# A change to a kernel

A Trainium2 kernel in Tile for eight cores. Each change is traced through the code before it is run; then its result is given, and at the end why.

## The inputs

From the reference program:

~~~python
D_MODEL = 1024
BATCH = 1
SEQ = 256
DEPTH = 2
N_MEM = 256
HEAD_DIM = 64
MIX_WIDTH = 3 * D_MODEL // 4
MIX_HEADS = MIX_WIDTH // HEAD_DIM
MEM_WIDTH = D_MODEL - MIX_WIDTH
MEM_HEADS = 4
MEM_HEAD_DIM = MEM_WIDTH // MEM_HEADS
DECAY_LORA = 64
AAA_LORA = 64
GATE_LORA = 128
LORA_TOTAL = DECAY_LORA + AAA_LORA + GATE_LORA
RWKV_COLS = 3 * MIX_WIDTH + LORA_TOTAL
CHUNK = 128
GMLP_GROUPS = MIX_HEADS
D_FF = 11 * D_MODEL // 4
N_EXPERTS = 8
TOP_K = 2
N_A = (DEPTH + 1) // 2
N_B = DEPTH // 2
RMS_EPS = 1e-6
GN_EPS = 64e-5
LN_EPS = 1e-5
kernel_name = "hybrid_rwkv7_gmlp_memxattn_moe"
_drawn_inputs = setup_float32
def setup_float32(seed: int = 0) -> dict:
    key = jax.random.key(0)
    ks = iter(jax.random.split(key, 40))
    nrm = lambda shape, scale: jax.random.normal(next(ks), shape, jnp.float32) * scale
    gain = lambda shape: 1.0 + nrm(shape, 0.02)
    d = D_MODEL
    return {
        "x": nrm((BATCH, SEQ, d), 1.0),
        "mem": nrm((BATCH, N_MEM, d), 1.0),
        "mem_norm_g": gain((d,)),
        "norm1_g": gain((DEPTH, d)),
        "w_kv_mem": nrm((DEPTH, d, 2 * MEM_WIDTH), d ** -0.5),
        "w_out": nrm((DEPTH, d, d), d ** -0.5),
        "norm2_g": gain((DEPTH, d)),
        "rwkv_w_in": nrm((N_A, d, RWKV_COLS + MEM_WIDTH), d ** -0.5),
        "rwkv_mu": jax.random.uniform(next(ks), (N_A, RWKV_COLS), jnp.float32, 0.0, 1.0),
        "rwkv_w0": jax.random.uniform(next(ks), (N_A, MIX_WIDTH), jnp.float32, -5.0, -0.5),
        "rwkv_w2": nrm((N_A, DECAY_LORA, MIX_WIDTH), 0.5 * DECAY_LORA ** -0.5),
        "rwkv_a0": nrm((N_A, MIX_WIDTH), 0.1),
        "rwkv_a2": nrm((N_A, AAA_LORA, MIX_WIDTH), AAA_LORA ** -0.5),
        "rwkv_g2": nrm((N_A, GATE_LORA, MIX_WIDTH), GATE_LORA ** -0.5),
        "rwkv_k_k": 0.85 + nrm((N_A, MIX_WIDTH), 0.05),
        "rwkv_k_a": 1.0 + nrm((N_A, MIX_WIDTH), 0.05),
        "rwkv_r_k": nrm((N_A, MIX_HEADS, HEAD_DIM), 0.1),
        "rwkv_lnx_w": gain((N_A, MIX_WIDTH)),
        "rwkv_lnx_b": nrm((N_A, MIX_WIDTH), 0.02),
        "ffn_w_gu": nrm((N_A, d, 2 * D_FF), d ** -0.5),
        "ffn_w_down": nrm((N_A, D_FF, d), D_FF ** -0.5),
        "gmlp_w_in": nrm((N_B, d, 2 * MIX_WIDTH + MEM_WIDTH), d ** -0.5),
        "gmlp_v_ln_g": gain((N_B, MIX_WIDTH)),
        "gmlp_v_ln_b": nrm((N_B, MIX_WIDTH), 0.02),
        "gmlp_w_s": nrm((N_B, GMLP_GROUPS, CHUNK, CHUNK), 0.5 * CHUNK ** -0.5),
        "gmlp_b_s": 1.0 + nrm((N_B, GMLP_GROUPS, CHUNK), 0.02),
        "moe_router": nrm((N_B, d, N_EXPERTS), d ** -0.5),
        "moe_w_gu": nrm((N_B, N_EXPERTS, d, 2 * D_FF), d ** -0.5),
        "moe_w_down": nrm((N_B, N_EXPERTS, D_FF, d), D_FF ** -0.5),
        "final_norm_g": gain((d,)),
    }
def setup_float32(seed=0):
    import zlib
    import numpy as np
    out = dict(_drawn_inputs(seed))
    spreads = {}
    factors = {'mem_norm_g': 3.955,
     'gmlp_v_ln_g': 78.681,
     'gmlp_v_ln_b': 64.0,
     'final_norm_g': 25.167,
     'rwkv_lnx_w': 9.791,
     'rwkv_lnx_b': 9.857,
     'gmlp_b_s': 24.333,
     'norm2_g': 4.217}
    for name, (base, spread) in spreads.items():
        noise = np.random.default_rng([zlib.crc32(name.encode()), seed]).standard_normal(out[name].shape)
        drawn = base * np.exp(spread * noise) if base else spread * noise
        out[name] = __import__('jax').numpy.asarray(drawn.astype(out[name].dtype))
    for name, factor in factors.items():
        out[name] = (out[name] * factor).astype(out[name].dtype)
    return out
def setup_inputs():
    return {k: jnp.asarray(v).astype(jnp.bfloat16) for k, v in setup_float32(0).items()}
~~~

## The kernel

This version passes the check below. Parts that the changes do not touch are left out, as marked.

~~~python
import math
import concourse.bass as bass
from concourse import mybir
from concourse.kernels.custom_comms import mesh
A = mybir.AluOpType
AF = mybir.ActivationFunctionType
BF = mybir.dt.bfloat16
F32 = mybir.dt.float32
FR = mybir.dt.float32r
FH = mybir.dt.float16
AX = mybir.AxisListType
RG = [list(range(8))]
ALL = ("core_a", "core_b", "hbm")
CW = math.exp(-0.5)
def input_shard_spec():
    return {
        "w_out": (None, None, ALL),
        "ffn_w_down": (None, None, ALL),
        "moe_w_gu": (None, ALL, None, None),
        "moe_w_down": (None, ALL, None, None),
    }
def kernel(tc, ins, outs):
# ... lines 23 to 29 left out
    th_v = pid_v % 2
    pid_a = act.partition_id()
    rp_a = pid_a % 6
    EN = mybir.EngineType
    DI = mybir.DependencyInfo(mybir.DependencyClass.Sync, mybir.DependencyReason.DATA)
    with tc.sbuf_pool(name="sb", bufs=1) as sb, tc.psum_pool(name="pp", bufs=5) as pp, tc.manual_schedule(
        engines={EN.Activation, EN.SP}
    ):
        cur = [sb]
        cmB = tc.sbuf_pool(name="sbB", bufs=1)
        B = cmB.__enter__()
        def S(shape, dt, name, tag=None, pool=None):
            return (pool or cur[0]).tile(shape, dt, name=name, tag=tag or name)
        def P(name, dt=F32, tag="ps"):
            n = 512 if dt in (F32, FR) else 1024
            if tag == "ps":
                return pp.tile([128, n], dt, name=name, tag="ps")
            return pp.tile([128, n], dt, name=name, tag=tag, bufs=2 if tag == "pm" else 1)
        def mm(out, lhsT, rhs, start=True, stop=True):
            return pe.matmul(out, lhsT=lhsT, rhs=rhs, start=start, stop=stop, skip_group_check=True)
        def after(inst, *others):
            for o in others:
                tc.add_manual_dep(inst.ins, o.ins.name, DI, reason="pace")
            return inst
# ... lines 54 to 56 left out
        def aff(out, in_, pattern, base, cm, op, fill=0.0):
            pool.affine_select(out=out, in_=in_, pattern=pattern, base=base, channel_multiplier=cm, compare_op=op, fill=fill)
# ... lines 59 to 65 left out
        wv = S([128, 8, 2, 128], BF, "wv", pool=B)
# ... lines 67 to 69 left out
        pw = P("pw", tag="pw")
        def warm(n, *insts, w=512):
            for _ in range(n):
                i = mm(pw[:, 0:w], wrm[:, 0:128], wrm[:, 0:w])
                if insts:
                    after(i, *insts)
# ... lines 76 to 89 left out
        win45 = S([128, 8, 256], BF, "win45", pool=B)
        sp.dma_start(out=win45[:], in_=wsrc[:, :, 2304:2560])
        sp.dma_start(out=rowsA[3:5, :], in_=ins["rwkv_mu"][0, 2304:2560].rearrange("(j c) -> j c", j=2))
        win = [S([128, 8, 128], BF, "win%d" % i, tag="win%d" % i, pool=B) for i in range(3)]
# ... lines 94 to 96 left out
        def winload(j):
            sp.dma_start(out=win[j][:], in_=wsrc[:, :, bass.ds(rp * 128 + 768 * j, 128)])
        for i, nm in enumerate(["rwkv_w0", "rwkv_a0", "rwkv_k_k", "rwkv_k_a"]):
# ... lines 100 to 103 left out
        wq0 = S([128, 8, 64], BF, "wq0", pool=B)
        wk = S([128, 8, 2, 64], BF, "wk", pool=B)
# ... lines 106 to 116 left out
        for i, nm in enumerate(["rwkv_lnx_w", "rwkv_lnx_b"]):
# ... lines 118 to 121 left out
        for i, nm in enumerate(["gmlp_v_ln_g", "gmlp_v_ln_b"]):
# ... lines 123 to 146 left out
        def load_mgu(i):
            j, h = i // 2, i % 2
            sl = slice(2816 * h + 256 * j, 2816 * h + 256 * j + 256)
            t = mgu[h, j] = S([128, 8, 256], BF, "mgu%d_%d" % (h, j), tag="mg%d" % i, pool=sb)
            return sp.dma_start(out=t[:], in_=mgs[:, :, sl])
        def load_wdn():
            for r in range(8):
                sp.dma_start(out=wdn[:, r, 0:2, :], in_=dsrc[r, 0:256].rearrange("(j p) c -> p j c", p=128))
            sp.dma_start(out=wdn[0:96, :, 2, :], in_=dsrc[:, 256:352].rearrange("r p c -> p r c"))
        def load_l1():
            for j in (1, 0):
                sp.dma_start(out=gw[:, :, j, :].bitcast(BF), in_=gwsrc[:, :, bass.ds(rp * 128 + 768 * j, 128)])
            sp.dma_start(out=wq1[:].bitcast(BF), in_=gwsrc[:, :, bass.ds(hq * 64 + 1536, 64)])
            sp.dma_start(out=ws_sb[:], in_=ins["gmlp_w_s"][0].rearrange("g t s -> t g s")[:, bass.ds(rp * 2, 2), :])
            sp.dma_start(out=bs_sb[:], in_=ins["gmlp_b_s"][0, bass.ds(rp * 2, 2), :])
            sp.dma_start(out=rt_sb[:], in_=ins["moe_router"][0, bass.ds(pid * 128, 128), :])
            sp.dma_start(out=wo[:, 1], in_=wosrc[1])
# ... lines 164 to 166 left out
        def prefetch(n, *insts):
            for _ in range(n):
                if nmg[0] < lim[0]:
                    d = load_mgu(nmg[0])
                    nmg[0] += 1
                    if insts:
                        after(d, *insts)
# ... lines 174 to 184 left out
        maskA = S([128, 4, 128], BF, "maskA", pool=B)
        maskB = S([128, 4, 128], BF, "maskB", pool=B)
        bdr = S([128, 128], FR, "bdr")
# ... lines 188 to 190 left out
        rst = S([128, 256], F32, "rst", pool=B)
# ... lines 192 to 214 left out
        cols = {}
        def mkcol(nm, rows, n, tag, *deps):
            pr = P("pr" + nm, BF, tag=tag)
            after(pe.transpose(pr[:, 0:n], rows[:], ident[0:n, 0:n]), *deps)
            c = S([128, n], F32, "col" + nm, pool=sb)
            dve.tensor_copy(out=c[:], in_=pr[:, 0:n])
            return c
        colG = mkcol("G", rowsG, 16, "pm")
        colA = colB = colC = None
        def C(i):
            if i < 16:
                return colG[:, i : i + 1]
            if 48 <= i < 53:
                return colA[:, i - 48 : i - 47]
            if 53 <= i < 57:
                return colB[:, i - 53 : i - 52]
            if 57 <= i < 60:
                return colC[:, i - 22 : i - 21]
            if i < 48:
                return colC[:, i - 16 : i - 15]
            return colC[:, i - 28 : i - 27]
        c1 = S([128, 16], F32, "c1")
        D = lambda i: c1[:, i : i + 1]
        cur[0] = B
        cmF = tc.manual_schedule(engines={EN.PE, EN.DVE, EN.Pool})
        cmF.__enter__()
        nT = S([128, 8, 256], FH, "nT")
        sx = S([128, 2], F32, "sx")
        pm = S([128, 5, 256], F32, "pm")
        xjk = pm[:, 0:2, :].rearrange("p a t -> p (a t)").bitcast(BF)
        i_nt = []
        for a in range(2):
            act.activation(xjk, x_sb[:, a, :], AF.Square, accum_out=sx[:, a : a + 1])
        def xT(a, k0, kn, eng):
            px_ = P("pxt", BF)
            ts = slice(a * 128, a * 128 + 128)
            for k in range(kn):
                pe.transpose(px_[:, k * 128 : k * 128 + 128], x_sb[:, a, (k0 + k) * 128 : (k0 + k) * 128 + 128], ident[:])
            if eng is dve:
                i_nt.append(dve.tensor_mul(
                    out=nT[:, k0 : k0 + kn, ts], in0=px_[:, 0 : kn * 128].rearrange("p (k t) -> p k t", t=128),
                    in1=colG[:, k0 : k0 + kn].unsqueeze(2).to_broadcast([128, kn, 128])))
            else:
                for k in range(kn):
                    act.activation(nT[:, k0 + k, ts], px_[:, k * 128 : k * 128 + 128], AF.Copy, scale=colG[:, k0 + k : k0 + k + 1])
        onesr = S([128, 128], FR, "onesr", pool=sb)
        def rsq_cols(src, nm):
            a_ = S([128, 2], F32, nm + "a")
            dve.tensor_scalar(out=a_[:], in0=src, scalar1=1.0 / 1024, scalar2=1e-6, op0=A.mult, op1=A.add)
            b_ = S([128, 2], F32, nm + "b")
            pool.tensor_tensor(out=b_[:], in0=a_[:], in1=mhalf[:], op=A.pow)
            return b_
        def bcast_cols(b_, nm, tag):
            dg = S([128, 2, 128], FR, nm + "dg", tag="n_dg")
            for a in range(2):
                dve.tensor_scalar(out=dg[:, a, :], in0=ident[:], scalar1=b_[:, a : a + 1], scalar2=None, op0=A.mult)
            p_ = P(nm + "p", tag=tag)
            mm(p_[:, 0:256], onesr[:], dg[:].rearrange("p a t -> p (a t)"))
            o = S([128, 256], F32, nm + "o", pool=sb if nm == "rsm" else None)
            act.copy(out=o[:], in_=p_[:, 0:256])
            return o
        xT(0, 0, 8, dve)
        dve.tensor_copy(out=onesr[:], in_=onesb[:])
        xT(1, 0, 4, act)
        xT(1, 4, 4, dve)
        warm(5, i_nt[0])
        rsx_b = rsq_cols(sx[:], "rsx")
        colA = mkcol("A", rowsA, 6, "pm")
        dve.tensor_scalar(out=c1[:, 0:5], in0=colA[:, 0:5], scalar1=-1.0, scalar2=1.0, op0=A.mult, op1=A.add)
        pmo = P("pmo", BF, tag="pm")
        for a in range(2):
            pe.transpose(pmo[:, a * 128 : a * 128 + 128], mo_sb[:, a, :], ident[:])
        sqo = S([128, 256], BF, "sqo")
        act.activation(sqo[:], pmo[:, 0:256], AF.Square)
        mto = S([128, 256], FH, "mto")
        act.activation(mto[:], pmo[:, 0:256], AF.Copy, scale=colA[:, 5:6])
        rsx = bcast_cols(rsx_b, "rsx", "ps")
        psm = P("psm", tag="pm")
        for a in range(2):
            mm(psm[:, a : a + 1], sqo[:, a * 128 : a * 128 + 128], onesb[:, 0:1], a == 0, True)
        stm = S([128, 2], F32, "stm")
        act.copy(out=stm[:], in_=psm[:, 0:2])
        memT = S([128, 8, 256], FH, "memT")
        stmg = S([128, 8, 2], F32, "stmg")
        def gather_part(dst, src, pattern="R p f -> S p R f"):
            mesh.tile_mesh_allgather_device(tc, dst, src, pattern, replica_groups=RG)
        with tc.collective(replica_groups=RG, shared_outs=[memT[:], stmg[:]], sems=2) as cc:
            i1 = cc.remote_dma_broadcast_einops(memT[:], mto[:], remote_sem=cc.sems[1], repeat="R p f -> S p R f")
            i2 = cc.remote_dma_broadcast_einops(stmg[:], stm[:], remote_sem=cc.sems[0], repeat="R p f -> S p R f")
            cc.wait_inc(cc.sems[1], i1, acquire=[memT[:]])
            cc.wait_inc(cc.sems[0], i2, acquire=[stmg[:]])
        r_, k_, v_, wa_, gd_ = [pm[:, i, :] for i in range(5)]
        wab = S([128, 256], FH, "wab")
        pjs, pps = {}, {}
        def proj_mm(i):
            ps = P("proj")
            for k in range(8):
                w = win[i][:, k, :] if i < 3 else win45[:, k, (i - 3) * 128 : (i - 2) * 128]
                last = mm(ps[:, 0:256], w, nT[:, k, :], k == 0, k == 7)
            pps[i] = ps
            return last
        def proj_s(i):
            ps = pps[i]
            pjs[i] = B.tile([128, 256], F32, name="pjs", tag="pjs", bufs=2)
            dve.tensor_mul(out=pjs[i][:], in0=ps[:, 0:256], in1=rsx[:])
            if i in (1, 3):
                dve.tensor_scalar(out=pm[:, i, :], in0=pjs[i][:], scalar1=D(i), scalar2=None, op0=A.mult)
            else:
                act.activation(pm[:, i, :], pjs[i][:], AF.Copy, scale=D(i))
        def proj_l(i):
            return dve.scalar_tensor_tensor(out=pm[:, i, 1:256], in0=pjs[i][:, 0:255], scalar=C(48 + i), in1=pm[:, i, 1:256], op0=A.mult, op1=A.add)
        proj_mm(3)
        proj_s(3)
        proj_l(3)
        dve.tensor_copy(out=wab[64:128, :], in_=wa_[64:128, :])
        act.activation(wab[0:64, :], wa_[0:64, :], AF.Tanh)
        proj_mm(4)
        proj_s(4)
        colB = mkcol("B", rowsB, 4, "pm")
        dve.tensor_scalar(out=c1[:, 5:9], in0=colB[:, 0:4], scalar1=0.5, scalar2=None, op0=A.mult)
        dve.tensor_scalar(out=c1[:, 9:10], in0=c1[:, 8:9], scalar1=-1.0, scalar2=1.0, op0=A.mult, op1=A.add)
        proj_l(4)
        pz = P("pz")
        mm(pz[:, 0:256], wa2[:, 0:128], wab[:])
        mm(pz[:, 256:512], wa2[:, 128:256], wab[:])
        tw = S([128, 256], F32, "tw")
        act.activation(tw[:], pz[:, 0:256], AF.Tanh, scale=0.5, bias=D(5))
        ta = S([128, 256], F32, "ta")
        act.activation(ta[:], pz[:, 256:512], AF.Tanh, scale=0.5, bias=D(6))
        tw1 = tw
        dve.tensor_scalar(out=tw1[:], in0=tw[:], scalar1=1.0, scalar2=None, op0=A.add)
        t1 = S([128, 256], F32, "t1")
        pool.tensor_scalar(out=t1[:], in0=ta[:], scalar1=D(8), scalar2=D(9), op0=A.mult, op1=A.add)
        proj_mm(1)
        tg = S([128, 256], F32, "tg")
        act.activation(tg[:], gd_, AF.Tanh, scale=0.5)
        act.preload_act_table_set("natural_log_exp_and_others")
        cum = S([128, 256], F32, "cum")
        dve.tensor_tensor_scan(out=cum[:], data0=rst[:], data1=tw1[:], initial=0.0, op0=A.mult, op1=A.add)
        proj_s(1)
        proj_l(1)
        kkr = S([128, 256], F32, "kkr", tag="kkn")
        dve.tensor_scalar(out=kkr[:], in0=k_, scalar1=C(55), scalar2=None, op0=A.mult)
        sqk = S([128, 256], FR, "sqk")
        dve.tensor_mul(out=sqk[:], in0=kkr[:], in1=kkr[:])
        cux = S([128, 256], F32, "cux", tag="gts")
        dve.tensor_sub(out=cux[:], in0=cum[:], in1=tw1[:])
        kp = S([128, 256], F32, "kp")
        pool.tensor_mul(out=kp[:], in0=t1[:], in1=k_)
        proj_mm(0)
        pk = P("pk")
        mm(pk[:, 0:256], bdr[:], sqk[:])
        rn = S([128, 256], F32, "rn")
        dve.tensor_scalar(out=rn[:], in0=pk[:, 0:256], scalar1=1e-24, scalar2=None, op0=A.max)
        i_pj = proj_mm(2)
        proj_s(0)
        proj_l(0)
        EW = S([128, 256], F32, "EW")
        EI = S([128, 256], F32, "EI")
        EX = S([128, 256], F32, "EX")
        act.activation(EI[:], cum[:], AF.Exp, scale=CW / 2)
        act.activation(EX[:], cux[:], AF.Exp, scale=-CW / 2)
        act.activation(rn[:], rn[:], AF.Ln, scale=float(2**20))
        act.activation(rn[:], rn[:], AF.Exp, scale=-0.5, bias=l10[:])
        ar = S([128, 2, 256], FR, "ar")
        al, rho = ar[:, 0, :], ar[:, 1, :]
        bn = S([128, 256], FR, "bn")
        ka = S([128, 256], FR, "ka")
        bt = S([128, 256], F32, "bt", tag="an")
        act.activation(EW[:], cum[:], AF.Exp, scale=-CW / 2)
        i_ka = dve.tensor_mul(out=ka[:], in0=kp[:], in1=EI[:])
        proj_s(2)
        kkn = kkr
        dve.tensor_mul(out=kkn[:], in0=kkr[:], in1=rn[:])
        dve.tensor_mul(out=al, in0=kkn[:], in1=EX[:])
        dve.scalar_tensor_tensor(out=bt[:], in0=ta[:], scalar=1.0, in1=kkn[:], op0=A.add, op1=A.mult)
        dve.scalar_tensor_tensor(out=bn[:], in0=bt[:], scalar=-0.5, in1=EI[:], op0=A.mult, op1=A.mult)
        i_rho = dve.tensor_mul(out=rho, in0=r_, in1=EW[:])
        prefetch(2, i_ka)
        UY = [S([128, 4, 128], FH, "UY%d" % h, tag="UY%d_0" % h) for h in range(2)]
        KR = [S([128, 4, 128], FH, "KR%d" % h) for h in range(2)]
        RK = [S([128, 2, 128], FH, "RK%d" % h) for h in range(2)]
        fl = "p i t -> p (i t)"
        for h in range(2):
            hp = slice(64 * h, 64 * h + 64)
            pu = P("pu")
            for a in range(2):
                ts = slice(a * 128, a * 128 + 128)
                mm(pu[:, a * 128 : a * 128 + 128], bn[hp, ts], al[hp, ts])
                mm(pu[:, 256 + a * 128 : 384 + a * 128], al[hp, ts], bn[hp, ts])
            dve.tensor_mul(out=UY[h][:].rearrange(fl), in0=pu[:], in1=maskA[:].rearrange(fl))
        XY = [[UY[h], S([128, 4, 128], FH, "UY%d_1" % h, tag=["win0", "win2"][h]), S([128, 4, 128], FH, "UY%d_2" % h, tag=["win1", "win45"][h])] for h in range(2)]
        def squaring(h, lev):
            nx = 1 + (lev % 2)
            xi = 0 if lev == 0 else 3 - nx
            X = XY[h][xi]
            if lev < 5:
                px = P("px")
                for a in range(2):
                    mm(px[:, a * 128 : a * 128 + 128], X[:, 2 + a, :], X[:, a, :])
                dve.tensor_copy(out=XY[h][nx][:, 0:2, :].rearrange(fl), in_=px[:, 0:256])
                if lev < 4:
                    py = P("py")
                    for a in range(2):
                        mm(py[:, a * 128 : a * 128 + 128], X[:, a, :], X[:, 2 + a, :])
                    act.copy(out=XY[h][nx][:, 2:4, :].rearrange(fl), in_=py[:, 0:256])
        squaring(0, 0)
        squaring(1, 0)
        proj_l(2)
        msum = S([128, 2], F32, "msum")
        dve.reduce_sum(out=msum[:], in_=stmg[:].rearrange("p r f -> p f r"), axis=AX.X)
        rsm_b = rsq_cols(msum[:], "rsm")
        pks = []
        for h in range(2):
            hp = slice(64 * h, 64 * h + 64)
            pkk = P("pkk")
            for a in range(2):
                ts = slice(a * 128, a * 128 + 128)
                mm(pkk[:, a * 128 : a * 128 + 128], ka[hp, ts], al[hp, ts])
                mm(pkk[:, 256 + a * 128 : 384 + a * 128], bn[hp, ts], rho[hp, ts])
            dve.tensor_mul(out=KR[h][:].rearrange(fl), in0=pkk[:], in1=maskB[:].rearrange(fl))
        tkm = S([128, 2, 3, 128], FR, "tkm")
        MT = S([128, 3, 128], FR, "MT")
        NW = S([128, 3, 128], FR, "NW")
# ... lines 439 to 441 left out
        vt = S([128, 2, 128], FH, "vt")
        kT = [S([64, 256], FH, "kT%d" % l, pool=sb) for l in range(2)]
        vm = S([128, 2, 2, 128], FH, "vm", pool=sb)
        rkf = [S([128, 256], F32, "rkf%d" % h, tag=["sqk", "t1"][h]) for h in range(2)]
        def mem_k(l, kk):
            if 0 in kk:
                kps[l] = P("pkm", tag="pm")
            for k in kk:
                mm(kps[l][0:64, 0:256], wk[:, k, l, :], memT[:, k, :], k == 0, k == 7)
            if 7 in kk:
                dve.tensor_mul(out=kT[l][:], in0=kps[l][0:64, 0:256], in1=rsm[0:64, :])
        def mem_v(a, kk):
            if a == 0 and 0 in kk:
                kps["v"] = P("pvm", tag="pm")
            for k in kk:
                mm(kps["v"][:, a * 256 : a * 256 + 256], memT[:, k, a * 128 : a * 128 + 128], wv[:, k], a == 0 and k == 0, k == 7)
            if a == 1 and 7 in kk:
                act.copy(out=vm[:].rearrange("p a l f -> p (a l f)"), in_=kps["v"][:])
        kps = {}
        for a in range(2):
            pt = P("ptk", tag="pm")
            ptv = pt[:, 0:384].rearrange("p (j c) -> p j c", j=3)
            ptvs.append(ptv)
            for j, t in enumerate((ka[:].bitcast(F32), v_, bn[:].bitcast(F32))):
                pe.transpose(ptv[:, j, :], t[:, a * 128 : a * 128 + 128], identf[:])
            act.copy(out=vt[:, a, :], in_=ptv[:, 1, :])
            act.copy(out=tkm[:, a], in_=ptv)
        prk = []
        for h in range(2):
            hp = slice(64 * h, 64 * h + 64)
            p_ = P("prk")
            prk.append(p_)
            for a in range(2):
                ts = slice(a * 128, a * 128 + 128)
                mm(p_[:, a * 128 : a * 128 + 128], ka[hp, ts], rho[hp, ts])
            act.copy(out=rkf[h][:], in_=p_[:, 0:256])
            pool.tensor_mul(out=RK[h][:].rearrange(fl), in0=rkf[h][:], in1=maskB[:, 2:4, :].rearrange(fl))
        pR = [pp.tile([128, 2, 2, 64], F32, name="pR%d" % h, tag="ps") for h in range(2)]
        RF = S([128, 2, 2, 2, 64], FR, "RF")
        Rh = [[S([128, 2, 2, 64], FH, "R%d_%d" % (h, i)) for i in range(2)] for h in range(2)]
        for h in range(2):
            hc = slice(64 * h, 64 * h + 64)
            for a in range(2):
                mm(pR[h][:, a, 0, :], al[:, a * 128 : a * 128 + 128], idenr[:, hc], a == 0, True)
            for a in range(2):
                mm(pR[h][:, a, 1, :], KR[h][:, a, :], vt[:, a, hc], False, True)
        def q_proj(l, src, wq, rsf=None):
            pq = P("pq", tag="pm")
            for k in range(8):
                mm(pq[0:64, 0:256], wq[:, k, :], src[:, k, :], k == 0, k == 7)
            qT = S([64, 128], FH, "qT%d" % l)
            sl = bass.ds(th_v * 128, 128)
            if rsf is None:
                dve.tensor_copy(out=qT[:], in_=pq[0:64, sl])
            else:
                dve.tensor_mul(out=qT[:], in0=pq[0:64, sl], in1=rsf[0:64, sl])
            return qT
        def attention_(l, qT, sc, res):
            pss = P("pss", tag="pm")
            mm(pss[:, 0:256], qT[:], kT[l][:])
            mx = S([128, 2], F32, "mx%d" % l)
            dve.reduce_max(out=mx[:, 0:1], in_=pss[:, 0:256], axis=AX.X)
            if sc is None:
                dve.tensor_scalar(out=mx[:, 1:2], in0=mx[:, 0:1], scalar1=-0.125, scalar2=None, op0=A.mult)
            else:
                dve.tensor_scalar(out=mx[:, 1:2], in0=mx[:, 0:1], scalar1=sc, scalar2=-1.0, op0=A.mult, op1=A.mult)
            yield
            pe_ = S([128, 256], F32, "pe%d" % l, tag="g3" if l else "kkn")
            sm = S([128, 2], F32, "sm%d" % l)
            act.activation(pe_[:], pss[:, 0:256], AF.Exp, scale=0.125 if sc is None else sc, bias=mx[:, 1:2], accum_out=sm[:, 0:1])
            dve.reciprocal(out=sm[:, 1:2], in_=sm[:, 0:1])
            pn = S([128, 256], FH, "pn%d" % l)
            dve.scalar_tensor_tensor(out=pn[:], in0=pe_[:], scalar=sm[:, 1:2], in1=rsm[:], op0=A.mult, op1=A.mult)
            yield
            ptp = P("ptp", FH, tag="pm")
            for a in range(2):
                pe.transpose(ptp[:, a * 128 : a * 128 + 128], pn[:, a * 128 : a * 128 + 128], idenh[:])
            pT = S([128, 256], FH, "pT%d" % l)
            dve.tensor_copy(out=pT[:], in_=ptp[:, 0:256])
            yield
            po = P("po", tag="pm")
            for a in range(2):
                mm(po[:, 0:128], vm[:, a, l, :], pT[:, a * 128 : a * 128 + 128], a == 0, a == 1)
            ot = S([128, 128], FH, "ot%d" % l)
            act.activation(ot[:], po[:, 0:128], AF.Copy, scale=1.0 / 64)
            res.append(ot)
            yield
        def attention(*args):
            res = []
            for _ in attention_(*args, res):
                pass
            return res[0]
        res0 = []
        sg = S([128, 256], FH, "sg")
        bo = S([128, 256], FR, "bo", tag="an")
        gts = S([128, 256], F32, "gts")
        pbs = S([128, 256], F32, "pbs", tag="EI")
        G1 = S([128, 256], F32, "G1")
        G2 = S([128, 256], F32, "G2")
        att0 = None
        for lev in range(6):
            nx = 1 + (lev % 2)
            xi = 0 if lev == 0 else 3 - nx
            def update(h):
                R = Rh[h][lev % 2]
                for a in range(2):
                    i = mm(pR[h][:, a].rearrange("p i k -> p (i k)"), XY[h][xi][:, a, :], R[:, a].rearrange("p i k -> p (i k)"), False, True)
                if lev < 5:
                    if h == 0:
                        dve.tensor_copy(out=Rh[h][(lev + 1) % 2][:], in_=pR[h][:])
                    else:
                        act.copy(out=Rh[h][(lev + 1) % 2][:], in_=pR[h][:])
                return i
            if lev == 0:
                dve.tensor_copy(out=Rh[0][0][:], in_=pR[0][:])
                act.copy(out=Rh[1][0][:], in_=pR[1][:])
                update(0)
                i_lev = update(1)
                rsm = bcast_cols(rsm_b, "rsm", "pm")
                qT0 = q_proj(0, nT, wq0, rsx)
                mem_k(0, range(8))
                colC = mkcol("C", rowsC, 38, "pm")
                pool.tensor_scalar(out=sg[:], in0=tg[:], scalar1=0.5, scalar2=0.5, op0=A.mult, op1=A.add)
                pool.tensor_scalar(out=bo[:], in0=r_, scalar1=C(57), scalar2=None, op0=A.mult)
                pool.tensor_mul(out=bo[:], in0=bo[:], in1=kp[:])
            else:
                for h in range(2):
                    squaring(h, lev)
                    i_lev = update(h)
                if lev == 1:
                    att0 = attention_(0, qT0, None, res0)
                    next(att0)
                    mem_v(0, range(8))
                elif lev == 2:
                    mem_v(1, range(8))
                    next(att0)
                elif lev == 3:
                    pg = P("pg")
                    mm(pg[:, 0:256], g2[:], sg[:])
                    next(att0)
                    act.activation(gts[:], pg[:, 0:256], AF.Copy, scale=1.0 / 64)
                elif lev == 4:
                    mem_k(1, range(8))
                    next(att0)
                    ot0 = res0[0]
                    og0 = S([128, 8, 128], FH, "og0", pool=sb)
                    gather_part(og0[:], ot0[:])
                    pool.tensor_scalar(out=G1[:], in0=gts[:], scalar1=C(58), scalar2=None, op0=A.mult)
                elif lev == 5:
                    pb = P("pb")
                    mm(pb[:, 0:256], bdr[:], bo[:])
                    act.copy(out=pbs[:], in_=pb[:, 0:256])
                    pool.tensor_mul(out=G2[:], in0=pbs[:], in1=v_)
                    pool.tensor_scalar(out=G2[:], in0=G2[:], scalar1=C(59), scalar2=None, op0=A.add)
                    pool.tensor_mul(out=G2[:], in0=G2[:], in1=gts[:])
            prefetch(1, i_lev)
        cmF.__exit__(None, None, None)
        RH = S([128, 2, 2, 2, 64], FH, "RH")
        dve.tensor_copy(out=RF[:, :, :, 0, :], in_=pR[0][:])
        i_rf = act.copy(out=RF[:, :, :, 1, :], in_=pR[1][:])
        act.copy(out=RH[:, :, :, 0, :], in_=pR[0][:])
        dve.tensor_copy(out=RH[:, :, :, 1, :], in_=pR[1][:])
        prefetch(2, i_rf)
        Wc = lambda c: EW[:, 64 * c + 63 : 64 * c + 64]
        Zb = [None] * 4
        for c in range(3):
            a, cp = c // 2, slice(64 * (c % 2), 64 * (c % 2) + 64)
            pM = P("pM")
            mm(pM[:, 128:256], tkm[cp, a, 0, :], tkm[cp, a, 1, :], True, False)
            mm(pM[:, 128:256], tkm[cp, a, 2, :], RF[cp, a, 1].rearrange("p h k -> p (h k)"), False, True)
            if c:
                pM2 = P("pM2", tag="pm")
                mm(pM2[:, 0:128], RF[cp, a, 0].rearrange("p h k -> p (h k)"), tkm[cp, a, 2, :])
            for h in range(2):
                hp, hc = slice(64 * h, 64 * h + 64), slice(128 + 64 * h, 192 + 64 * h)
                act.activation(NW[hp, c, 64 * h : 64 * h + 64], pM[hp, hc], AF.Copy, scale=EW[hp, 64 * c + 63 : 64 * c + 64])
            if c:
                for h in range(2):
                    hp = slice(64 * h, 64 * h + 64)
                    dve.tensor_add(out=MT[hp, c, hp], in0=pM2[hp, hp], in1=identf[hp, hp])
            if c == 0:
# ... lines 623 to 651 left out
        act.copy(out=yb[:], in_=pY[:, 0:256])
# ... lines 653 to 666 left out
        for k in range(8):
# ... lines 668 to 670 left out
            else:
                after(dve.tensor_scalar(out=w, in0=w.bitcast(BF), scalar1=C(16 + k), scalar2=None, op0=A.mult), i_mix)
        def out_proj(l, mg, og, res, res16, nm):
            po = P("pop")
            for r in range(8):
# ... lines 676 to 687 left out
            return xn, xb, i
        def squares(xg, nm):
            sq = S([128, 8, 256], BF, nm + "_sq", tag="g3")
            for k in range(8):
                if k % 2 == 0:
                    act.activation(sq[:, k, :], xg[:, k, :], AF.Square)
                else:
                    dve.tensor_mul(out=sq[:, k, :], in0=xg[:, k, :], in1=xg[:, k, :])
            return sq
# ... lines 697 to 710 left out
        def mdn_alloc(i, kn, tg_):
            t = mdn[i] = S([128, kn, 1024], BF, "mdn%d" % i, tag=tg_)
            for q in range(0, kn, 2):
                mdq.append((t, 8 * i, q))
        def prefetch_d(n, *insts):
            for _ in range(n):
                if mdq:
                    t, k0, q = mdq.pop(0)
                    after(sp.dma_start(out=t[:, q : q + 2, :], in_=mds[:, k0 + q : k0 + q + 2, :]), *insts)
        def prefetch_any(n, *insts):
            for _ in range(n):
                if nmg[0] < 22:
                    prefetch(1, *insts)
                else:
                    prefetch_d(1, *insts)
        FT = [(0, 128), (128, 128), (256, 96)]
# ... lines 727 to 732 left out
        for j, (f0, fn) in enumerate(FT):
            pf = pp.tile([128, 2, 256], F32, name="pf", tag="ps")
# ... lines 735 to 750 left out
        for j, (f0, fn) in enumerate(FT):
            gu = gus[j]
            dve.tensor_mul(out=gu[0:fn], in0=fps[j][0:fn], in1=rs1[0:fn, :].unsqueeze(1).to_broadcast([fn, 2, 256]))
            sl = CP.tile([128, 256], F32, name="sl", tag="sm_", bufs=2)
# ... lines 755 to 779 left out
        warm(5, dve.scalar_tensor_tensor(out=x2b[:], in0=pd[:, 0:256], scalar=4.0, in1=x116[:], op0=A.mult, op1=A.add))
# ... lines 781 to 895 left out
        act.copy(out=x3t[:].rearrange("p a c -> p (a c)"), in_=px3[:, 0:256])
# ... lines 897 to 971 left out
        ST = S([128, 256], BF, "ST")
# ... lines 973 to 978 left out
        dve.reduce_sum(out=gs[:], in_=pgs[:, 0:2], axis=AX.X)
# ... lines 980 to 993 left out
        for j2 in range(11):
            pge = pp.tile([128, 2, 2, 128], F32, name="pge", tag="ps")
# ... lines 996 to 999 left out
            sm_ = CP.tile([128, 2, 128], F32, name="sm_", tag="sm_", bufs=2)
# ... lines 1001 to 1011 left out
        for q in range(2):
# ... lines 1013 to 1020 left out
            for c2 in range(2 * q, 2 * q + 2):
                pcm = pp.tile([128, 2, 8, 32], F32, name="pcm", tag="ps")
# ... lines 1023 to 1031 left out
        with tc.If(nsel > 128):
# ... lines 1033 to 1057 left out
            for j2 in range(11):
                pge = pp.tile([128, 2, 2, 128], F32, name="pge2", tag="ps")
# ... lines 1060 to 1063 left out
                sm_ = CP.tile([128, 2, 128], F32, name="sm2_", tag="sm_", bufs=2)
# ... lines 1065 to 1074 left out
            for c2 in range(4):
                pcm = pp.tile([128, 2, 8, 32], F32, name="pcm2", tag="ps")
# ... lines 1077 to 1107 left out
~~~

## The check

Each version is built for the chip and then run in the instruction-level simulator with its race detector on. The run must end, and the outputs must be finite and agree with the reference within bounds. A version can fail by a data race, a semaphore race, a deadlock, NaN or inf, wrong values, a read of memory that it has not written, or a refusal by the build. The simulator fills memory that was never written with NaN and refuses most reads of bytes that still belong to an earlier tile. Tile gives a tile its slot at its first write; tiles of one tag take their slots in the order in which the code first writes them, while other ready work may be reordered; a deadlock over slots is found when the kernel is built.

## Change 1, to the kernel above

~~~diff
--- before.py
+++ after.py
@@ -258,6 +258,15 @@
                 for k in range(kn):
                     act.activation(nT[:, k0 + k, ts], px_[:, k * 128 : k * 128 + 128], AF.Copy, scale=colG[:, k0 + k : k0 + k + 1])
         onesr = S([128, 128], FR, "onesr", pool=sb)
+        pjs, pps = {}, {}
+        def proj_mm(i, kk=range(8)):
+            if 0 in kk:
+                pps[i] = P("proj")
+            ps = pps[i]
+            for k in kk:
+                w = win[i][:, k, :] if i < 3 else win45[:, k, (i - 3) * 128 : (i - 2) * 128]
+                last = mm(ps[:, 0:256], w, nT[:, k, :], k == 0, k == 7)
+            return last
         def rsq_cols(src, nm):
             a_ = S([128, 2], F32, nm + "a")
             dve.tensor_scalar(out=a_[:], in0=src, scalar1=1.0 / 1024, scalar2=1e-6, op0=A.mult, op1=A.add)
@@ -268,17 +277,21 @@
             dg = S([128, 2, 128], FR, nm + "dg", tag="n_dg")
             for a in range(2):
                 dve.tensor_scalar(out=dg[:, a, :], in0=ident[:], scalar1=b_[:, a : a + 1], scalar2=None, op0=A.mult)
+            if nm == "rsx":
+                proj_mm(3, range(4))
             p_ = P(nm + "p", tag=tag)
             mm(p_[:, 0:256], onesr[:], dg[:].rearrange("p a t -> p (a t)"))
+            if nm == "rsx":
+                proj_mm(3, range(4, 8))
             o = S([128, 256], F32, nm + "o", pool=sb if nm == "rsm" else None)
             act.copy(out=o[:], in_=p_[:, 0:256])
             return o
         xT(0, 0, 8, dve)
         dve.tensor_copy(out=onesr[:], in_=onesb[:])
         xT(1, 0, 4, act)
+        rsx_b = rsq_cols(sx[:], "rsx")
         xT(1, 4, 4, dve)
-        warm(5, i_nt[0])
-        rsx_b = rsq_cols(sx[:], "rsx")
+        warm(7, i_nt[0])
         colA = mkcol("A", rowsA, 6, "pm")
         dve.tensor_scalar(out=c1[:, 0:5], in0=colA[:, 0:5], scalar1=-1.0, scalar2=1.0, op0=A.mult, op1=A.add)
         pmo = P("pmo", BF, tag="pm")
@@ -305,14 +318,6 @@
             cc.wait_inc(cc.sems[0], i2, acquire=[stmg[:]])
         r_, k_, v_, wa_, gd_ = [pm[:, i, :] for i in range(5)]
         wab = S([128, 256], FH, "wab")
-        pjs, pps = {}, {}
-        def proj_mm(i):
-            ps = P("proj")
-            for k in range(8):
-                w = win[i][:, k, :] if i < 3 else win45[:, k, (i - 3) * 128 : (i - 2) * 128]
-                last = mm(ps[:, 0:256], w, nT[:, k, :], k == 0, k == 7)
-            pps[i] = ps
-            return last
         def proj_s(i):
             ps = pps[i]
             pjs[i] = B.tile([128, 256], F32, name="pjs", tag="pjs", bufs=2)
@@ -323,20 +328,24 @@
                 act.activation(pm[:, i, :], pjs[i][:], AF.Copy, scale=D(i))
         def proj_l(i):
             return dve.scalar_tensor_tensor(out=pm[:, i, 1:256], in0=pjs[i][:, 0:255], scalar=C(48 + i), in1=pm[:, i, 1:256], op0=A.mult, op1=A.add)
-        proj_mm(3)
         proj_s(3)
         proj_l(3)
         dve.tensor_copy(out=wab[64:128, :], in_=wa_[64:128, :])
         act.activation(wab[0:64, :], wa_[0:64, :], AF.Tanh)
-        proj_mm(4)
-        proj_s(4)
+        proj_mm(1)
+        proj_s(1)
+        proj_l(1)
+        kkr = S([128, 256], F32, "kkr", tag="kkn")
         colB = mkcol("B", rowsB, 4, "pm")
+        dve.tensor_scalar(out=kkr[:], in0=k_, scalar1=C(55), scalar2=None, op0=A.mult)
         dve.tensor_scalar(out=c1[:, 5:9], in0=colB[:, 0:4], scalar1=0.5, scalar2=None, op0=A.mult)
         dve.tensor_scalar(out=c1[:, 9:10], in0=c1[:, 8:9], scalar1=-1.0, scalar2=1.0, op0=A.mult, op1=A.add)
-        proj_l(4)
+        sqk = S([128, 256], FR, "sqk")
+        dve.tensor_mul(out=sqk[:], in0=kkr[:], in1=kkr[:])
         pz = P("pz")
         mm(pz[:, 0:256], wa2[:, 0:128], wab[:])
         mm(pz[:, 256:512], wa2[:, 128:256], wab[:])
+        proj_mm(4)
         tw = S([128, 256], F32, "tw")
         act.activation(tw[:], pz[:, 0:256], AF.Tanh, scale=0.5, bias=D(5))
         ta = S([128, 256], F32, "ta")
@@ -345,64 +354,83 @@
         dve.tensor_scalar(out=tw1[:], in0=tw[:], scalar1=1.0, scalar2=None, op0=A.add)
         t1 = S([128, 256], F32, "t1")
         pool.tensor_scalar(out=t1[:], in0=ta[:], scalar1=D(8), scalar2=D(9), op0=A.mult, op1=A.add)
-        proj_mm(1)
+        proj_s(4)
+        cum = S([128, 256], F32, "cum")
+        dve.tensor_tensor_scan(out=cum[:], data0=rst[:], data1=tw1[:], initial=0.0, op0=A.mult, op1=A.add)
+        proj_l(4)
         tg = S([128, 256], F32, "tg")
         act.activation(tg[:], gd_, AF.Tanh, scale=0.5)
         act.preload_act_table_set("natural_log_exp_and_others")
-        cum = S([128, 256], F32, "cum")
-        dve.tensor_tensor_scan(out=cum[:], data0=rst[:], data1=tw1[:], initial=0.0, op0=A.mult, op1=A.add)
-        proj_s(1)
-        proj_l(1)
-        kkr = S([128, 256], F32, "kkr", tag="kkn")
-        dve.tensor_scalar(out=kkr[:], in0=k_, scalar1=C(55), scalar2=None, op0=A.mult)
-        sqk = S([128, 256], FR, "sqk")
-        dve.tensor_mul(out=sqk[:], in0=kkr[:], in1=kkr[:])
-        cux = S([128, 256], F32, "cux", tag="gts")
-        dve.tensor_sub(out=cux[:], in0=cum[:], in1=tw1[:])
         kp = S([128, 256], F32, "kp")
         pool.tensor_mul(out=kp[:], in0=t1[:], in1=k_)
-        proj_mm(0)
         pk = P("pk")
         mm(pk[:, 0:256], bdr[:], sqk[:])
         rn = S([128, 256], F32, "rn")
         dve.tensor_scalar(out=rn[:], in0=pk[:, 0:256], scalar1=1e-24, scalar2=None, op0=A.max)
-        i_pj = proj_mm(2)
-        proj_s(0)
-        proj_l(0)
+        cux = S([128, 256], F32, "cux", tag="gts")
+        dve.tensor_sub(out=cux[:], in0=cum[:], in1=tw1[:])
         EW = S([128, 256], F32, "EW")
         EI = S([128, 256], F32, "EI")
         EX = S([128, 256], F32, "EX")
-        act.activation(EI[:], cum[:], AF.Exp, scale=CW / 2)
-        act.activation(EX[:], cux[:], AF.Exp, scale=-CW / 2)
         act.activation(rn[:], rn[:], AF.Ln, scale=float(2**20))
         act.activation(rn[:], rn[:], AF.Exp, scale=-0.5, bias=l10[:])
+        act.activation(EX[:], cux[:], AF.Exp, scale=-CW / 2)
+        act.activation(EI[:], cum[:], AF.Exp, scale=CW / 2)
+        proj_mm(0)
+        proj_s(0)
+        act.activation(EW[:], cum[:], AF.Exp, scale=-CW / 2)
         ar = S([128, 2, 256], FR, "ar")
         al, rho = ar[:, 0, :], ar[:, 1, :]
         bn = S([128, 256], FR, "bn")
         ka = S([128, 256], FR, "ka")
         bt = S([128, 256], F32, "bt", tag="an")
-        act.activation(EW[:], cum[:], AF.Exp, scale=-CW / 2)
-        i_ka = dve.tensor_mul(out=ka[:], in0=kp[:], in1=EI[:])
-        proj_s(2)
         kkn = kkr
         dve.tensor_mul(out=kkn[:], in0=kkr[:], in1=rn[:])
         dve.tensor_mul(out=al, in0=kkn[:], in1=EX[:])
         dve.scalar_tensor_tensor(out=bt[:], in0=ta[:], scalar=1.0, in1=kkn[:], op0=A.add, op1=A.mult)
         dve.scalar_tensor_tensor(out=bn[:], in0=bt[:], scalar=-0.5, in1=EI[:], op0=A.mult, op1=A.mult)
+        i_ka = dve.tensor_mul(out=ka[:], in0=kp[:], in1=EI[:])
+        proj_l(0)
         i_rho = dve.tensor_mul(out=rho, in0=r_, in1=EW[:])
         prefetch(2, i_ka)
+        i_pj = proj_mm(2)
+        msum = S([128, 2], F32, "msum")
+        dve.reduce_sum(out=msum[:], in_=stmg[:].rearrange("p r f -> p f r"), axis=AX.X)
+        rsm_b = rsq_cols(msum[:], "rsm")
         UY = [S([128, 4, 128], FH, "UY%d" % h, tag="UY%d_0" % h) for h in range(2)]
         KR = [S([128, 4, 128], FH, "KR%d" % h) for h in range(2)]
         RK = [S([128, 2, 128], FH, "RK%d" % h) for h in range(2)]
         fl = "p i t -> p (i t)"
+        pus, pkks, kps = [], [], {}
+        def q_proj(l, src, wq, rsf=None):
+            pq = P("pq", tag="pm")
+            for k in range(8):
+                mm(pq[0:64, 0:256], wq[:, k, :], src[:, k, :], k == 0, k == 7)
+            qT = S([64, 128], FH, "qT%d" % l)
+            sl = bass.ds(th_v * 128, 128)
+            if rsf is None:
+                dve.tensor_copy(out=qT[:], in_=pq[0:64, sl])
+            else:
+                dve.tensor_mul(out=qT[:], in0=pq[0:64, sl], in1=rsf[0:64, sl])
+            return qT
+        qT0 = q_proj(0, nT, wq0, rsx)
+        kps["k"] = P("pkm", tag="pm")
         for h in range(2):
             hp = slice(64 * h, 64 * h + 64)
-            pu = P("pu")
+            pus.append(P("pu"))
             for a in range(2):
                 ts = slice(a * 128, a * 128 + 128)
-                mm(pu[:, a * 128 : a * 128 + 128], bn[hp, ts], al[hp, ts])
-                mm(pu[:, 256 + a * 128 : 384 + a * 128], al[hp, ts], bn[hp, ts])
-            dve.tensor_mul(out=UY[h][:].rearrange(fl), in0=pu[:], in1=maskA[:].rearrange(fl))
+                mm(pus[h][:, a * 128 : a * 128 + 128], bn[hp, ts], al[hp, ts])
+                mm(pus[h][:, 256 + a * 128 : 384 + a * 128], al[hp, ts], bn[hp, ts])
+            for k in range(8):
+                mm(kps["k"][0:64, h * 256 : h * 256 + 256], wk[:, k, h, :], memT[:, k, :], h == 0 and k == 0, k == 7)
+        for h in range(2):
+            hp = slice(64 * h, 64 * h + 64)
+            pkks.append(P("pkk"))
+            for a in range(2):
+                ts = slice(a * 128, a * 128 + 128)
+                mm(pkks[h][:, a * 128 : a * 128 + 128], ka[hp, ts], al[hp, ts])
+                mm(pkks[h][:, 256 + a * 128 : 384 + a * 128], bn[hp, ts], rho[hp, ts])
         XY = [[UY[h], S([128, 4, 128], FH, "UY%d_1" % h, tag=["win0", "win2"][h]), S([128, 4, 128], FH, "UY%d_2" % h, tag=["win1", "win45"][h])] for h in range(2)]
         def squaring(h, lev):
             nx = 1 + (lev % 2)
@@ -418,21 +446,15 @@
                     for a in range(2):
                         mm(py[:, a * 128 : a * 128 + 128], X[:, a, :], X[:, 2 + a, :])
                     act.copy(out=XY[h][nx][:, 2:4, :].rearrange(fl), in_=py[:, 0:256])
+        dve.tensor_mul(out=UY[0][:].rearrange(fl), in0=pus[0][:], in1=maskA[:].rearrange(fl))
         squaring(0, 0)
+        dve.tensor_mul(out=UY[1][:].rearrange(fl), in0=pus[1][:], in1=maskA[:].rearrange(fl))
         squaring(1, 0)
+        dve.tensor_mul(out=KR[0][:].rearrange(fl), in0=pkks[0][:], in1=maskB[:].rearrange(fl))
+        proj_s(2)
+        dve.tensor_mul(out=KR[1][:].rearrange(fl), in0=pkks[1][:], in1=maskB[:].rearrange(fl))
         proj_l(2)
-        msum = S([128, 2], F32, "msum")
-        dve.reduce_sum(out=msum[:], in_=stmg[:].rearrange("p r f -> p f r"), axis=AX.X)
-        rsm_b = rsq_cols(msum[:], "rsm")
-        pks = []
-        for h in range(2):
-            hp = slice(64 * h, 64 * h + 64)
-            pkk = P("pkk")
-            for a in range(2):
-                ts = slice(a * 128, a * 128 + 128)
-                mm(pkk[:, a * 128 : a * 128 + 128], ka[hp, ts], al[hp, ts])
-                mm(pkk[:, 256 + a * 128 : 384 + a * 128], bn[hp, ts], rho[hp, ts])
-            dve.tensor_mul(out=KR[h][:].rearrange(fl), in0=pkk[:], in1=maskB[:].rearrange(fl))
+        rsm = bcast_cols(rsm_b, "rsm", "ps")
         tkm = S([128, 2, 3, 128], FR, "tkm")
         MT = S([128, 3, 128], FR, "MT")
         NW = S([128, 3, 128], FR, "NW")
@@ -443,21 +465,12 @@
         kT = [S([64, 256], FH, "kT%d" % l, pool=sb) for l in range(2)]
         vm = S([128, 2, 2, 128], FH, "vm", pool=sb)
         rkf = [S([128, 256], F32, "rkf%d" % h, tag=["sqk", "t1"][h]) for h in range(2)]
-        def mem_k(l, kk):
-            if 0 in kk:
-                kps[l] = P("pkm", tag="pm")
-            for k in kk:
-                mm(kps[l][0:64, 0:256], wk[:, k, l, :], memT[:, k, :], k == 0, k == 7)
-            if 7 in kk:
-                dve.tensor_mul(out=kT[l][:], in0=kps[l][0:64, 0:256], in1=rsm[0:64, :])
-        def mem_v(a, kk):
-            if a == 0 and 0 in kk:
-                kps["v"] = P("pvm", tag="pm")
-            for k in kk:
-                mm(kps["v"][:, a * 256 : a * 256 + 256], memT[:, k, a * 128 : a * 128 + 128], wv[:, k], a == 0 and k == 0, k == 7)
-            if a == 1 and 7 in kk:
-                act.copy(out=vm[:].rearrange("p a l f -> p (a l f)"), in_=kps["v"][:])
-        kps = {}
+        pvm = P("pvm", tag="pm")
+        for a in range(2):
+            for k in range(8):
+                mm(pvm[:, a * 256 : a * 256 + 256], memT[:, k, a * 128 : a * 128 + 128], wv[:, k], a == 0 and k == 0, k == 7)
+        for l in range(2):
+            dve.tensor_mul(out=kT[l][:], in0=kps["k"][0:64, l * 256 : l * 256 + 256], in1=rsm[0:64, :])
         for a in range(2):
             pt = P("ptk", tag="pm")
             ptv = pt[:, 0:384].rearrange("p (j c) -> p j c", j=3)
@@ -466,6 +479,7 @@
                 pe.transpose(ptv[:, j, :], t[:, a * 128 : a * 128 + 128], identf[:])
             act.copy(out=vt[:, a, :], in_=ptv[:, 1, :])
             act.copy(out=tkm[:, a], in_=ptv)
+        act.copy(out=vm[:].rearrange("p a l f -> p (a l f)"), in_=pvm[:])
         prk = []
         for h in range(2):
             hp = slice(64 * h, 64 * h + 64)
@@ -485,20 +499,10 @@
                 mm(pR[h][:, a, 0, :], al[:, a * 128 : a * 128 + 128], idenr[:, hc], a == 0, True)
             for a in range(2):
                 mm(pR[h][:, a, 1, :], KR[h][:, a, :], vt[:, a, hc], False, True)
-        def q_proj(l, src, wq, rsf=None):
-            pq = P("pq", tag="pm")
-            for k in range(8):
-                mm(pq[0:64, 0:256], wq[:, k, :], src[:, k, :], k == 0, k == 7)
-            qT = S([64, 128], FH, "qT%d" % l)
-            sl = bass.ds(th_v * 128, 128)
-            if rsf is None:
-                dve.tensor_copy(out=qT[:], in_=pq[0:64, sl])
-            else:
-                dve.tensor_mul(out=qT[:], in0=pq[0:64, sl], in1=rsf[0:64, sl])
-            return qT
         def attention_(l, qT, sc, res):
             pss = P("pss", tag="pm")
             mm(pss[:, 0:256], qT[:], kT[l][:])
+            yield
             mx = S([128, 2], F32, "mx%d" % l)
             dve.reduce_max(out=mx[:, 0:1], in_=pss[:, 0:256], axis=AX.X)
             if sc is None:
@@ -509,6 +513,7 @@
             pe_ = S([128, 256], F32, "pe%d" % l, tag="g3" if l else "kkn")
             sm = S([128, 2], F32, "sm%d" % l)
             act.activation(pe_[:], pss[:, 0:256], AF.Exp, scale=0.125 if sc is None else sc, bias=mx[:, 1:2], accum_out=sm[:, 0:1])
+            yield
             dve.reciprocal(out=sm[:, 1:2], in_=sm[:, 0:1])
             pn = S([128, 256], FH, "pn%d" % l)
             dve.scalar_tensor_tensor(out=pn[:], in0=pe_[:], scalar=sm[:, 1:2], in1=rsm[:], op0=A.mult, op1=A.mult)
@@ -516,12 +521,14 @@
             ptp = P("ptp", FH, tag="pm")
             for a in range(2):
                 pe.transpose(ptp[:, a * 128 : a * 128 + 128], pn[:, a * 128 : a * 128 + 128], idenh[:])
+            yield
             pT = S([128, 256], FH, "pT%d" % l)
             dve.tensor_copy(out=pT[:], in_=ptp[:, 0:256])
             yield
             po = P("po", tag="pm")
             for a in range(2):
                 mm(po[:, 0:128], vm[:, a, l, :], pT[:, a * 128 : a * 128 + 128], a == 0, a == 1)
+            yield
             ot = S([128, 128], FH, "ot%d" % l)
             act.activation(ot[:], po[:, 0:128], AF.Copy, scale=1.0 / 64)
             res.append(ot)
@@ -557,39 +564,31 @@
                 act.copy(out=Rh[1][0][:], in_=pR[1][:])
                 update(0)
                 i_lev = update(1)
-                rsm = bcast_cols(rsm_b, "rsm", "pm")
-                qT0 = q_proj(0, nT, wq0, rsx)
-                mem_k(0, range(8))
                 colC = mkcol("C", rowsC, 38, "pm")
                 pool.tensor_scalar(out=sg[:], in0=tg[:], scalar1=0.5, scalar2=0.5, op0=A.mult, op1=A.add)
                 pool.tensor_scalar(out=bo[:], in0=r_, scalar1=C(57), scalar2=None, op0=A.mult)
                 pool.tensor_mul(out=bo[:], in0=bo[:], in1=kp[:])
+                att0 = attention_(0, qT0, None, res0)
+                next(att0)
             else:
                 for h in range(2):
                     squaring(h, lev)
+                    if lev < 5:
+                        next(att0, None)
                     i_lev = update(h)
-                if lev == 1:
-                    att0 = attention_(0, qT0, None, res0)
-                    next(att0)
-                    mem_v(0, range(8))
-                elif lev == 2:
-                    mem_v(1, range(8))
-                    next(att0)
-                elif lev == 3:
+                if lev == 3:
                     pg = P("pg")
                     mm(pg[:, 0:256], g2[:], sg[:])
-                    next(att0)
+                    pb = P("pb", tag="pm")
+                    mm(pb[:, 0:256], bdr[:], bo[:])
+                elif lev == 4:
+                    next(att0, None)
                     act.activation(gts[:], pg[:, 0:256], AF.Copy, scale=1.0 / 64)
-                elif lev == 4:
-                    mem_k(1, range(8))
-                    next(att0)
                     ot0 = res0[0]
                     og0 = S([128, 8, 128], FH, "og0", pool=sb)
                     gather_part(og0[:], ot0[:])
                     pool.tensor_scalar(out=G1[:], in0=gts[:], scalar1=C(58), scalar2=None, op0=A.mult)
                 elif lev == 5:
-                    pb = P("pb")
-                    mm(pb[:, 0:256], bdr[:], bo[:])
                     act.copy(out=pbs[:], in_=pb[:, 0:256])
                     pool.tensor_mul(out=G2[:], in0=pbs[:], in1=v_)
                     pool.tensor_scalar(out=G2[:], in0=G2[:], scalar1=C(59), scalar2=None, op0=A.add)
~~~

### Trace

1. The diff, hunk by hunk.
 - `proj_mm` moves up and gains `kk`. It touches `pps`, tag `ps`, `win`/`win45` and `nT`.
 - `bcast_cols`, for `rsx` only, runs `proj_mm(3)` in two halves around its own matmul.
 - `rsq_cols(sx)` moves before the third `xT`, and `warm` goes from 5 to 7.
 - The old `proj_mm` is removed. Projection order becomes 3, 1, 4, 0, 2, with `kkr`, `sqk`, `cum`, `cux` and the Exps reordered.
 - `msum`/`rsm_b`, `q_proj` and the layer-0 query move up. The keys of both layers share one `pm` bank, `kps["k"]`, interleaved with `pu`. `pkk` moves ahead of the squarings.
 - `proj_s(2)` moves behind `KR[0]`. `rsm` goes to tag `ps` before the level loop. `mem_k`/`mem_v` become inline code with `pvm`.
 - `attention_` gains yields. The level loop steps it between `squaring` and `update`.
 - `pb` goes to tag `pm` at level 3, and the `gts` activation to level 4.

2. Split `proj_mm(3)`. The first call has `0 in kk`, so it takes a `proj` bank and issues k=0 with `start`. The next matmul writes `rsxp`, a different tile and so a different bank. Then k=4..7 run with `start` false. Could the `rsxp` start clear the open sum? The Trainium skill says that a starting matmul clears bits only in the bank containing its output, times the quadrants it writes. Two live tiles hold two banks here, so the partial sum is kept. All of `nT` is written by the three `xT` calls above, and `win45` is loaded above.

3. `rsx_b` moved. It reads `sx`, whose two Squares are traced before the first `xT`. `bcast_cols` still follows it. `warm(7, i_nt[0])` runs after `i_nt` has entries.

4. Names and values in the new projection order. `proj_s(1)` needs `rsx` and `D(1)`; `c1[:, 0:5]` is written before `bcast_cols`. `kkr` reads `C(55)` = `colB[:, 2]`, and `colB` is assigned one line earlier. `D(5)`, `D(6)`, `D(8)` and `D(9)` are written before `tw`, `ta` and `t1`. `cum` needs `tw1`, which stands above it. `cux` follows `cum`, and EX follows `cux` on ACT. `ka` needs `kp` and EI. `rho` needs `proj_l(0)` and EW. Each read has its writer before it in the text.

5. `pjs` has two slots. The order is 3, 1, 4, 0, 2. `proj_l(3)` precedes `proj_s(4)`, `proj_l(1)` precedes `proj_s(0)`, and `proj_l(4)` precedes `proj_s(2)`. No third live tile arises. The other shared tags hold too: `gts` (`cux` before `gts`), `kkn` (`kkr` before `pe0`), `sqk`, `t1`, `an` and `EI` are each last read before the successor's first write in code order.

6. Tag `ps`, five slots, with PE, DVE, Pool, ACT and SP all in written order in this region. Does the late `proj_s(2)` choke the tag? After `pkk1` the live tiles are proj2, pu0, pu1, pkk0 and pkk1: five, full.
 - `px` of `squaring(0,0)` needs one free. `dve.tensor_mul(out=UY[0]...)` comes first on DVE, needs only pu0, and frees it.
 - `py0` then needs another. The `px0` copy is next on DVE, needs only the px0 matmuls, and frees it.
 - `px1` takes pu1's slot after the `UY[1]` multiply. `py1` takes px1's slot or that of the ACT-copied py0.
 - `KR[0]` frees pkk0 and `proj_s(2)` frees proj2. `rsmp` finds a slot.
 No DVE or ACT instruction in this chain waits for PE work behind the blocked matmul, so the cycle suspected here does not form.

7. `rsmp` itself. PE waits for the two `dg` writes, which follow `proj_l(2)` on DVE, which waits for ACT's `pm[:, 2]`. ACT reaches that after the py0 and py1 copies, both of whose matmuls are earlier on PE. The ACT copy to `rsm` follows. This stalls but does not loop.

8. Tag `pm`, two slots. `prB` is copied out. `pq` is freed by the `qT0` multiply, early on DVE. `pkm` stays live to the `kT` multiplies and `pvm` takes the second slot. `ptk0` must wait for `pkm`: the `kT` multiplies need only `pkm` and `rsm`, both produced ahead of `ptk0` on PE. `pvm` is copied only after both `ptk` trips, so `ptk1` must use `ptk0`'s slot. ACT's `vt` and `tkm` copies for a=0 come before anything for a=1 and free it. `ptvs` keeps a view; in the printed lines only those copies read it.

9. Key bank. For h=0, k=0 `start` clears the bank over partitions 0-63. For h=1, k=0 `start` is false on columns 256-511, whose bits are now clear. The Trainium skill says that such a matmul overwrites, so nothing stale is added. Interleaved `pu` matmuls use other banks. `pu` contracts over 64 partitions at start 0 or 64, which are different row tiles, but each h has its own bank; `pkm` contracts over all 128. No bank collects two row tiles.

10. Memory arrivals. `memT` and `stmg` are acquired by `wait_inc` in unchanged text above their new first readers. The readers are still PE and DVE, and the moved reads come after the acquire.

11. Generator count. `attention_` now yields eight times. Level 0: pss. Level 1: max, exp. Level 2: pn, ptp. Level 3: pT, po. Level 4, h=0: the eighth, which appends `ot`. At h=1 and in the `elif`, `next(att0, None)` meets the end and returns None. So `res0[0]` exists when `gather_part` reads it.

12. Slots in the loop. On `ps`, `pR0`, `pR1` and `pg` are held into level 4, leaving two. Level 4 uses only one `px` per h, each copied by DVE at once. On `pm`, level 3 has `po` and `pb`; `pss` was freed by the Exp and `ptp` by the `pT` copy at h=0. `ot` frees `po` at level 4 and `pbs` frees `pb` at level 5, before `pM2`.

13. Operands of the moved block. `bo` and `sg` are written by Pool at level 0, before level 3. `gts` is written at level 4, before G1 and the level-5 G2. Pool touches only SBUF there.

14. Tags `win0`/`win2`: the first writes of `UY0_1` and `UY1_1` follow `proj_mm(0)` and `proj_mm(2)`, both issued before `pu`. No new SBUF tile is added. Later use of the removed `mem_k`, `mem_v` or `pks` could stand only in left-out lines; no printed line uses them.

15. Weighing. No fault was found. The riskiest place is `proj2` holding a `ps` slot across four `pu`/`pkk` banks; it is closed by the `UY[0]` multiply standing before `squaring(0, 0)`. Next is `ptk1` beside the held `pvm`, closed by the `tkm` copy for a=0. The forecast is that the version passes.

Verdict before the run: it passes the check (chance of passing: 85 in 100).

### Result

The version passed the check.

## Why change 1 passed

A near version deadlocked:

~~~text
concourse.bass_interp.DeadlockException: Deadlock detected!
Tile pb_736 (needed by I-737, InstMatmult from kernel.py::49) is waiting for a slot of tag 'pw' of pool 'pp' (bufs=1); all of that tag's slots are held by pw_125.
If the tiles on a line above must be live at the same time, raise bufs= for their tag or give some of them another tag.
Core 0, ins I-741, InstMatmult from kernel.py::49 deadlocked waiting for instruction I-737, InstMatmult from kernel.py::49 to start in instruction I-741
Core 0, ins I-742, InstMatmult from kernel.py::49 deadlocked waiting for instruction I-741, InstMatmult from kernel.py::49 to start in instruction I-742
[cut]
~~~

From that version to this one:

~~~diff
--- before.py
+++ after.py
@@ -580,5 +580,5 @@
                     pg = P("pg")
                     mm(pg[:, 0:256], g2[:], sg[:])
-                    pb = P("pb", tag="pw")
+                    pb = P("pb", tag="pm")
                     mm(pb[:, 0:256], bdr[:], bo[:])
                 elif lev == 4:
~~~

The nearest break is the slot for `pb`, which the change moves from the five-slot `ps` tag at level 5 to `P("pb", tag="pm")` at level 3.

`pm` has two slots. At level 3 `pss` has been read by the Exp at level 1, and `ptp` is released by the `pT` copy in level 3's h=0 step. So `po` takes one slot and `pb` the other. The `ot` activation frees `po` at level 4. `act.copy(out=pbs[:], in_=pb[:, 0:256])` frees `pb` at level 5, before `pM2` needs a slot.

The near version differs only in `tag="pw"`. That tag has one slot, since `P` gives `bufs=2 if tag == "pm" else 1`, and `pw` holds it. `pw` is still needed by the later `warm(5, dve.scalar_tensor_tensor(out=x2b[:]...`, whose matmuls `after` holds behind that instruction, far downstream of this loop. The message agrees: `pb_736`, needed by I-737, waits for tag 'pw', "all of that tag's slots are held by pw_125", and I-741 and I-742 wait behind it.

The rule is in the message: tiles that must be live together need enough slots in their tag. The slot counts and lifetimes come from the code.

On a chip. No chip run of this version is shown, and a pass in the simulator leaves that open.

The trace in hindsight. Step 12 decided it: it placed `po` and `pb` in the two `pm` slots and named what frees each. Steps 6 to 8 closed the other slot risks.

Recounted: eight yields; five `ps` tiles live after pkk1; three held into level 4, leaving two; two `pm` slots. All agree with the code.

Step 15 ranked `proj2` as riskiest, while the near run broke at `pb`.

The pass settles in the simulator the doubts over the split `proj_mm(3)`, the shared key bank and the slot order. Steps 8 and 14 leaned on left-out lines not using `ptvs`, `mem_k`, `mem_v` or `pks` otherwise; the pass settles that too.

To carry over. When a change moves a PSUM tile to another tag, list that tag's slots and which tiles still have a later use when the moved tile is first written; a one-slot tag held by a long-lived warm-up tile cannot lend its slot.
